# A change to a kernel

A Trainium2 kernel in Tile. Each change is traced through the code before it is run; then its result is given, and at the end why.

## The inputs

From the reference program:

~~~python
D_MODEL = 2048
BATCH = 1
SEQ = 256
DEPTH = 2
N_MIXERS = 2
CHUNK = 128
GMLP_EXPAND = 2
GMLP_WIDTH = GMLP_EXPAND * D_MODEL
GMLP_GROUPS = 16
GMLP_GROUP_DIM = GMLP_WIDTH // GMLP_GROUPS
SB_HEAD_DIM = 128
SB_HEADS = D_MODEL // SB_HEAD_DIM
SB_WIDTH = SB_HEADS * SB_HEAD_DIM
Q_BLOCK = 128
N_A = (DEPTH + 1) // 2
N_B = DEPTH // 2
EPS = 1e-6
kernel_name = "hybrid_gmlp_stickbreaking_trunk"
_drawn_inputs = setup_inputs
def setup_inputs(seed: int = 0) -> dict:
    key = jax.random.key(seed)
    ks = jax.random.split(key, 12)
    f32 = jnp.float32
    x = jax.random.normal(ks[0], (BATCH, SEQ, D_MODEL), f32)
    norm_g = 1.0 + 0.02 * jax.random.normal(ks[1], (DEPTH, D_MODEL), f32)
    a_w_in = jax.random.normal(ks[2], (N_A, D_MODEL, 3 * GMLP_WIDTH), f32) * D_MODEL ** -0.5
    a_v_norm_g = 1.0 + 0.02 * jax.random.normal(ks[3], (N_A, GMLP_WIDTH), f32)
    a_w_s = jax.random.normal(ks[4], (N_A, GMLP_GROUPS, CHUNK, CHUNK), f32) * (0.5 * CHUNK ** -0.5)
    a_b_s = 1.0 + 0.1 * jax.random.normal(ks[5], (N_A, GMLP_GROUPS, CHUNK), f32)
    a_w_out = jax.random.normal(ks[6], (N_A, GMLP_WIDTH, D_MODEL), f32) * GMLP_WIDTH ** -0.5
    b_w_in = jax.random.normal(ks[7], (N_B, D_MODEL, 4 * SB_WIDTH), f32) * D_MODEL ** -0.5
    b_w_out = jax.random.normal(ks[8], (N_B, SB_WIDTH, D_MODEL), f32) * SB_WIDTH ** -0.5
    final_g = 1.0 + 0.02 * jax.random.normal(ks[9], (D_MODEL,), f32)
    return {"x": x, "norm_g": norm_g, "a_w_in": a_w_in, "a_v_norm_g": a_v_norm_g,
            "a_w_s": a_w_s, "a_b_s": a_b_s, "a_w_out": a_w_out,
            "b_w_in": b_w_in, "b_w_out": b_w_out, "final_g": final_g}
def setup_inputs(seed=0):
    import zlib
    import numpy as np
    out = dict(_drawn_inputs(seed))
    spreads = {}
    factors = {'norm_g': 3.383, 'a_v_norm_g': 8.0, 'final_g': 2.786}
    for name, (base, spread) in spreads.items():
        noise = np.random.default_rng([zlib.crc32(name.encode()), seed]).standard_normal(out[name].shape)
        drawn = base * np.exp(spread * noise) if base else spread * noise
        out[name] = __import__('jax').numpy.asarray(drawn.astype(out[name].dtype))
    for name, factor in factors.items():
        out[name] = (out[name] * factor).astype(out[name].dtype)
    return out
~~~

## The kernel

This version passes the check below. Parts that the changes do not touch are left out, as marked.

~~~python
from contextlib import ExitStack
import concourse.bass as bass
import concourse.tile as tile
from concourse import mybir
from concourse.masks import make_identity
from concourse._compat import with_exitstack
F32 = mybir.dt.float32
F32R = mybir.dt.float32r
BF16 = mybir.dt.bfloat16
AF = mybir.ActivationFunctionType
ALU = mybir.AluOpType
# ... lines 12 to 19 stand in the diff
    nc = tc.nc
    PSUM = bass.MemoryType.PSUM
    NT, D = x.shape[1], x.shape[2]
    S = NT * P
    W = a_w_out.shape[0]
    G = wst.shape[1]
    GD = W // G
    H = D // P
    KD = D // P
    NC = D // CB
    NV = W // CB
    TPB = CB // P
    GPB = CB // GD
    QS = float(P) ** -0.5
    const = ctx.enter_context(tc.tile_pool(name="const", bufs=1))
    big = ctx.enter_context(tc.tile_pool(name="big", bufs=1))
    wraw = ctx.enter_context(tc.tile_pool(name="wraw", bufs=3))
    wspl = ctx.enter_context(tc.tile_pool(name="wspl", bufs=5))
    sraw = ctx.enter_context(tc.tile_pool(name="sraw", bufs=1))
    jk = ctx.enter_context(tc.tile_pool(name="jk", bufs=2))
    ps_acc = ctx.enter_context(tc.tile_pool(name="ps_acc", bufs=5, space=PSUM))
    ps_ms = ctx.enter_context(tc.tile_pool(name="ps_ms", bufs=3, space=PSUM))
    ident = const.tile([P, P], F32, name="ident")
    make_identity(nc, ident)
    half = const.tile([P, NT], F32, name="half")
    nc.vector.memset(half, -0.5)
    tbl = const.tile([P, NT], F32, name="tbl")
    nc.scalar.activation(tbl, half, AF.Gelu_apprx_tanh)
    warm = jk.tile([P, CB], BF16, tag="junk", name="warm")
    nc.vector.memset(warm, 0.0)
    for i in range(WARM):
        wps = ps_acc.tile([P, CB], F32, tag="acc", name=f"wps{i}")
        nc.tensor.matmul(wps, warm[:, 0:P], warm, start=True, stop=True)
    NG = 2 * KD
# ... lines 54 to 60 stand in the diff
        tot = const.tile([P, NT], F32, name=f"{name}_tot")
        nc.vector.tensor_reduce(tot, ssq[:, :, idx, 0:nparts], axis=mybir.AxisListType.X, op=ALU.add)
        ms = const.tile([P, NT], F32, name=f"{name}_ms")
        nc.vector.tensor_scalar(ms, tot, 1.0 / n, EPS, op0=ALU.mult, op1=ALU.add)
        r = const.tile([P, NT], F32, name=f"{name}_r")
        nc.gpsimd.tensor_tensor(r, ms, half, op=ALU.pow)
        return r
    def squares(h, c, layer, n):
        for t in range(NT):
            junk = jk.tile([P, CB], BF16, tag="junk", name=f"junk{layer}_{c}_{t}")
            nc.scalar.activation(junk[:, 0:n], h[:, t, c * CB:c * CB + n], AF.Square,
                                 accum_out=ssq[:, t, layer, c:c + 1])
    def cut(raw, n, name):
        hi = wspl.tile([P, 2, CB], F32R, tag="hi", name=f"{name}_hi")
        nc.scalar.copy(hi[:, 0:n], raw[:, 0:n])
        lo = wspl.tile([P, 2, CB], F32R, tag="lo", name=f"{name}_lo")
        nc.vector.tensor_sub(lo[:, 0:n], raw[:, 0:n], f(hi[:, 0:n]))
        return hi, lo
    def terms(acc, lh, ll, hi, lo, first, last):
        nc.tensor.matmul(acc, lh, hi, start=first, stop=False, skip_group_check=True)
        nc.tensor.matmul(acc, lh, lo, start=False, stop=False, skip_group_check=True)
        nc.tensor.matmul(acc, ll, hi, start=False, stop=last, skip_group_check=True)
    class Left:
        def __init__(self, hi, lo):
            self.hi, self.lo, self.s, self.ks = hi, lo, None, 0
        def part(self, k, t):
            sl = slice(t * P, (t + 1) * P)
            return self.hi[:, k, sl], self.lo[:, k, sl]
        def sums(self, ks, out, name):
# ... lines 90 to 101 stand in the diff
            nc.vector.tensor_sub(s2, s1, a11)
            nc.vector.tensor_sub(s4, a12, s2)
            for i, si in enumerate((s1, s2, s3, s4)):
                nc.scalar.copy(out[:, 0, i], si)
                nc.vector.tensor_sub(out[:, 1, i], si, f(out[:, 0, i]))
# ... lines 107 to 125 stand in the diff
            for g, (k0, n) in enumerate(self.groups):
                hi, lo = cut(b[g], n, f"{self.name}_{nm}{g}")
                for kk in range(n):
# ... lines 129 to 134 stand in the diff
                nc.vector.tensor_sub(into[g], b0[g], b1[g])
        def head(self):
            left = self.left
            self.b11, self.b12 = self.load(0, 0), self.load(0, 1)
            self.b22, self.b21 = self.load(1, 1), self.load(1, 0)
            self.a = self.bank("a")
            yield from self.block(self.b11, lambda k: left.part(k, 0), self.a, "p1", True)
            self.minus(self.b11, self.b12, self.b11)
            self.e = self.bank("e")
# ... lines 144 to 150 stand in the diff
                    pass
            a, e = self.a, self.e
            b = self.bank("b")
            nc.scalar.copy(b, a)
            es = jk.tile([P, CB], F32, tag="es", bufs=1, name=f"{self.name}_es")
            nc.scalar.copy(es, e)
            block(b11, lambda k: left.sum_part(1, k), b, "p6")
            c = self.bank("c")
            nc.scalar.copy(c, b)
            self.minus(b12, b22, b12)
            block(b21, lambda k: left.part(off + k, 0), a, "p2")
            nc.vector.tensor_add(b, b, es)
            block(b12, lambda k: left.sum_part(2, k), c, "p7")
            d = self.bank("d")
            nc.scalar.copy(d, c)
            self.minus(b11, b21, b11)
            block(b22, lambda k: left.sum_part(3, k), b, "p3")
            block(b11, lambda k: left.part(off + k, 1), d, "p4")
            nc.vector.tensor_add(c, c, es)
            self.banks = ((a, d), (b, c))
            if self.mid is not None:
                self.mid()
            for _ in self.column(0):
# ... lines 174 to 190 stand in the diff
        tail = pending.pop() if pending else iter(())
        for _ in pair.head():
            next(tail, None)
        flush(tail)
        pair.body()
        pending.append(pair.column(1))
# ... lines 197 to 206 stand in the diff
            nc.sync.dma_start(raw, src(k0, m))
            hi = wspl.tile([P, m, n], F32R, tag="hi", name=f"{name}_{k0}_hi")
            nc.scalar.copy(hi, raw)
            lo = wspl.tile([P, m, n], F32R, tag="lo", name=f"{name}_{k0}_lo")
            nc.vector.tensor_sub(lo, raw, f(hi))
# ... lines 212 to 218 stand in the diff
        def src(k0, n, j):
            n0 = (c0, c1)[j]
            return w3[:, k0:k0 + n, n0:n0 + CB]
        return src
    def block_of(w, n0, n):
        w3 = w.rearrange("(k p) n -> p k n", p=P)
        return lambda k0, m: w3[:, k0:k0 + m, n0:n0 + n]
    def transposed(pt, get):
        for j in range(2):
            for t in range(NT):
                nc.tensor.transpose(pt[:, j, t * P:(t + 1) * P], get(j, t), ident)
    def home(tag, shape, dtype, name):
        return big.tile(shape, dtype, tag=tag, name=name)
    x_hi = home("x_hi", [P, KD, S], F32R, "x0_hi")
    x_lo = home("x_lo", [P, KD, S], F32R, "x0_lo")
# ... lines 234 to 291 stand in the diff
        mixed = {}
        rv = None
        def mixing(b):
            vg = pa.tile([P, CB], F32, tag="vg", name=f"vg{b}")
            nc.gpsimd.dma_start(vg, a_v_norm_g[0:1, b * CB:(b + 1) * CB].to_broadcast([P, CB]))
            ws = pb.tile([P, GPB, P], F32, tag="ws", name=f"ws{b}")
            nc.gpsimd.dma_start(ws, wst[:, b * GPB:(b + 1) * GPB, :])
            nc.gpsimd.affine_select(ws, ws, pattern=[[0, GPB], [1, P]], compare_op=ALU.is_ge, fill=0.0,
                                    base=0, channel_multiplier=-1)
            wh = pb.tile([P, GPB, P], F32R, tag="wh", name=f"wh{b}")
            wl = pb.tile([P, GPB, P], F32R, tag="wl", name=f"wl{b}")
            nc.scalar.copy(wh, ws)
            nc.vector.tensor_sub(wl, ws, f(wh))
            mixed[b] = []
            for t in range(NT):
                vh = pb.tile([P, CB], F32R, tag="vh", name=f"vh{b}_{t}")
                vl = pb.tile([P, CB], F32R, tag="vl", name=f"vl{b}_{t}")
                vs = v[:, t, b * CB:(b + 1) * CB]
                nc.scalar.activation(vh, vs, AF.Identity, scale=rv[:, t:t + 1])
                nc.vector.scalar_tensor_tensor(vl, vs, rv[:, t:t + 1], f(vh), op0=ALU.mult, op1=ALU.subtract)
                mp = ps_ms.tile([P, CB], F32, tag="ms", name=f"mix{b}_{t}")
                for j in range(GPB):
                    o = mp[:, j * GD:(j + 1) * GD]
                    sl = slice(j * GD, (j + 1) * GD)
                    nc.tensor.matmul(o, wh[:, j, :], vh[:, sl], start=True, stop=False)
                    nc.tensor.matmul(o, wh[:, j, :], vl[:, sl], start=False, stop=False)
                    nc.tensor.matmul(o, wl[:, j, :], vh[:, sl], start=False, stop=True)
                ym = pa.tile([P, CB], F32, tag=f"ym{t}", bufs=2, name=f"ym{b}_{t}")
                nc.vector.tensor_mul(ym, mp, vg)
                mixed[b].append(ym)
# ... lines 322 to 328 stand in the diff
                    sl = slice(i * GD, (i + 1) * GD)
                    nc.vector.scalar_tensor_tensor(ym[:, sl], ym[:, sl], cols[:, NG + g:NG + g + 1], sg[:, sl],
                                                   op0=ALU.add, op1=ALU.mult)
            else:
                y = v[:, t, b * CB:(b + 1) * CB]
                nc.scalar.activation(y, bank, AF.Gelu_apprx_tanh, scale=r1[:, t:t + 1])
                nc.vector.tensor_mul(y, y, ym)
        def mid_gu(b):
            nonlocal rv
            if rv is None:
# ... lines 339 to 347 stand in the diff
    with ExitStack() as lo_:
        po = lo_.enter_context(tc.tile_pool(name="po", bufs=1))
        h = po.tile([P, NT, D], F32, name="h")
        nc.sync.dma_start(h, x)
# ... lines 352 to 358 stand in the diff
            transposed(pt, lambda j, t: h[:, t, (k2 * 2 + j) * P:(k2 * 2 + j + 1) * P])
            for j in range(2):
                k = k2 * 2 + j
                g = cols[:, KD + k:KD + k + 1]
# ... lines 363 to 390 stand in the diff
            squares(h, c, 2, CB)
# ... lines 392 to 413 stand in the diff
    keep = pd.tile([P, 2, P], F32, name="keep")
    nc.vector.memset(keep, 1.0)
    def causal(ap):
        nc.gpsimd.affine_select(ap, ap, pattern=[[0, 2], [1, P]], compare_op=ALU.is_gt, fill=0.0,
                                base=0, channel_multiplier=-1)
    causal(keep)
# ... lines 420 to 443 stand in the diff
            vl = pd.tile([P, CB], F32R, tag="vl", bufs=2, name=f"bvl{hg}")
            nc.scalar.activation(vh, bank, AF.Identity, scale=r2[:, 0:1])
            nc.vector.scalar_tensor_tensor(vl, bank, r2[:, 0:1], f(vh), op0=ALU.mult, op1=ALU.subtract)
            parts["v", hg] = None, vh, vl
        else:
# ... lines 449 to 460 stand in the diff
        for j in range(2):
            e = pr * 2 + j
            nc.tensor.matmul(A[:, j, :], kh[:, e, 0:P], qh[:, e, :], start=(j == 0), stop=False,
                             skip_group_check=True)
            nc.tensor.matmul(A[:, j, :], kh[:, e, 0:P], ql[:, e, :], start=False, stop=False,
                             skip_group_check=True)
            nc.tensor.matmul(A[:, j, :], kl[:, e, 0:P], qh[:, e, :], start=False, stop=True,
                             skip_group_check=True)
            nc.tensor.matmul(Bt[:, j, :], kf[:, e, :], qf[:, e, :], start=(j == 0), stop=True,
                             skip_group_check=True)
        az = pd.tile([P, SA + SB], F32, tag="az", name=f"az{n}")
        nc.scalar.activation(az[:, 0:SA], A.rearrange("p j t -> p (j t)"), AF.Abs)
        nc.scalar.activation(az[:, SA:], Bt.rearrange("p j t -> p (j t)"), AF.Abs)
        nc.scalar.activation(az, az, AF.Exp, scale=-1.0)
        nc.scalar.activation(az, az, AF.Ln, bias=1.0)
        sp = az
        spA = sp[:, 0:SA].rearrange("p (j t) -> p j t", j=2)
        spB = sp[:, SA:].rearrange("p (j t) -> p j t", j=2)
        nc.vector.scalar_tensor_tensor(sp[:, 0:SA], A.rearrange("p j t -> p (j t)"), 0.0, az[:, 0:SA],
                                       op0=ALU.max, op1=ALU.add)
        nc.vector.scalar_tensor_tensor(sp[:, SA:], Bt.rearrange("p j t -> p (j t)"), 0.0, az[:, SA:],
                                       op0=ALU.max, op1=ALU.add)
        nc.vector.tensor_mul(spA[:, :, 0:P], spA[:, :, 0:P], keep)
        nc.vector.tensor_mul(spB, spB, keep)
        sh = pd.tile([P, SA + SB], F32R, tag="sh", name=f"sh{n}")
# ... lines 486 to 491 stand in the diff
            nc.tensor.matmul(A[:, :, P:S], mones, part[:, SA:], start=False, stop=True,
# ... lines 493 to 509 stand in the diff
            cs = slice(e * P, (e + 1) * P)
            nc.tensor.matmul(O[:, j, :], vh[:, cs], ah[:, j, :], start=(j == 0), stop=False,
                             skip_group_check=True)
            nc.tensor.matmul(O[:, j, :], vl[:, cs], ah[:, j, :], start=False, stop=False,
                             skip_group_check=True)
            nc.tensor.matmul(O[:, j, :], vh[:, cs], al[:, j, :], start=False, stop=False,
                             skip_group_check=True)
            nc.tensor.matmul(O[:, j, P:S], vf[:, cs], aB[:, j, :], start=False, stop=True,
                             skip_group_check=True)
# ... lines 519 to 564 stand in the diff
    yl = Left(y_hi, y_lo)
    h = home("v", [P, NT, D], F32, "h2")
    nc.sync.dma_start(h, hs)
    CH = CB // 2
    blocks = [(c * CB, CB) for c in range(NC - 1)] + [(D - CB, CH), (D - CH, CH)]
    sqf = const.tile([P, NT, len(blocks)], F32, name="sqf")
    def finish(i, t, acc):
        n0, n = blocks[i]
        hs = h[:, t, n0:n0 + n]
        nc.vector.tensor_add(hs, acc, hs)
        junk = pe.tile([P, CB], BF16, tag="junk", bufs=2, name=f"junkf{i}_{t}")
        nc.scalar.activation(junk[:, 0:n], hs, AF.Square, accum_out=sqf[:, t, i:i + 1])
        nc.vector.tensor_mul(hs, hs, gf[:, n0:n0 + n])
    def store(t):
        tot = const.tile([P, 1], F32, name=f"nf_tot{t}")
        nc.vector.tensor_reduce(tot, sqf[:, t, :], axis=mybir.AxisListType.X, op=ALU.add)
        ms = const.tile([P, 1], F32, name=f"nf_ms{t}")
        nc.vector.tensor_scalar(ms, tot, 1.0 / D, EPS, op0=ALU.mult, op1=ALU.add)
        r = const.tile([P, 1], F32, name=f"nf_r{t}")
        nc.gpsimd.tensor_tensor(r, ms, half[:, 0:1], op=ALU.pow)
        for c in range(NC):
            sl = slice(c * CB, (c + 1) * CB)
            if c == 1:
                nc.scalar.activation(h[:, t, sl], h[:, t, sl], AF.Identity, scale=r)
            else:
# ... lines 590 to 596 stand in the diff
    m = 2 * CB // n
    last = []
    for k0 in range(0, H, m):
        raw = wraw.tile([P, m, n], F32, tag="raw", name=f"f{i}_{k0}_raw")
        nc.sync.dma_start(raw, block_of(b_w_out, n0, n)(k0, m))
        hi = wspl.tile([P, m, n], F32R, tag="hi", name=f"f{i}_{k0}_hi")
        nc.scalar.copy(hi, raw)
        lo = wspl.tile([P, m, n], F32R, tag="lo", name=f"f{i}_{k0}_lo")
        nc.vector.tensor_sub(lo, raw, f(hi))
        last.append((hi, lo))
    for t in range(NT):
        acc = ps_acc.tile([P, CB], F32, tag="acc", name=f"f{i}_acc{t}")
        for k in range(H):
            hi, lo = last[k // m]
            lh, ll = yl.part(k, t)
            terms(acc[:, 0:n], lh, ll, hi[:, k % m, :], lo[:, k % m, :], k == 0, k == H - 1)
        finish(i, t, acc[:, 0:n])
        store(t)
TCKW = {"schedule_with_timeline_sim": True}
_OUT = ((P, 2, 2048), "float32")
def kernel(x, norm_g, a_w_in, a_v_norm_g, a_w_s, a_b_s, a_w_out, b_w_in, b_w_out, final_g):
    import numpy as np
    import concourse.bacc as bacc
    from concourse.bass_utils import run_bass_kernel_spmd
    x, norm_g, a_w_s, a_b_s = (np.asarray(a) for a in (x, norm_g, a_w_s, a_b_s))
    d = x.shape[2]
    laid = {
        "x": x[0].reshape(2, P, d).transpose(1, 0, 2),
        "xt": x[0].T.reshape(d // P, P, 2 * P).transpose(1, 0, 2),
        "gcols": np.concatenate([norm_g.reshape(-1, P), a_b_s[0]]).T,
        "wst": a_w_s[0].transpose(2, 0, 1),
        "a_w_in": a_w_in[0], "a_v_norm_g": a_v_norm_g, "a_w_out": a_w_out[0],
        "b_w_in": b_w_in[0], "b_w_out": b_w_out[0], "final_g": final_g,
# ... lines 630 to 632 left out
    for name, a in laid.items():
        a = np.ascontiguousarray(a)
        arrays[f"in_{name}"] = a
        args.append(nc.dram_tensor(f"in_{name}", a.shape, mybir.dt.from_np(a.dtype), kind="ExternalInput").ap())
    args.append(nc.dram_tensor("out_0", _OUT[0], mybir.dt.from_np(np.dtype(_OUT[1])), kind="ExternalOutput").ap())
# ... lines 638 to 641 left out
~~~

## The check

Each version is built for the chip and then run in the instruction-level simulator with its race detector on. The run must end, and the outputs must be finite and agree with the reference within bounds. A version can fail by a data race, a semaphore race, a deadlock, NaN or inf, wrong values, a read of memory that it has not written, or a refusal by the build. The simulator fills memory that was never written with NaN and refuses most reads of bytes that still belong to an earlier tile. Tile gives a tile its slot at its first write; tiles of one tag take their slots in the order in which the code first writes them, while other ready work may be reordered; a deadlock over slots is found when the kernel is built.

## Change 1, to the kernel above

~~~diff
--- before.py
+++ after.py
@@ -12,8 +12,10 @@
 P = 128
 EPS = 1e-6
 CB = 512
-WARM = 10
-KS = 3
+WARM = 13
+KS_A = 4
+KS_GU = 3
+KS_B = 4
 @with_exitstack
 def trunk_kernel(ctx: ExitStack, tc: tile.TileContext, x, xt, gcols, wst, a_w_in, a_v_norm_g,
                  a_w_out, b_w_in, b_w_out, final_g, out):
@@ -54,7 +56,6 @@
     cols = const.tile([P, NG + G], F32, name="cols")
     nc.scalar.dma_start(cols, gcols)
     ssq = const.tile([P, NT, 3, NV], F32, name="ssq")
-    es = const.tile([P, CB], F32, name="es")
     def f(ap):
         return ap.bitcast(F32)
     def rstd(idx, nparts, n, name):
@@ -90,12 +91,12 @@
             full = []
             for i in range(2):
                 sl = slice(i * ks, (i + 1) * ks)
-                fl = sraw.tile([P, 4, S], F32, tag=f"b1{i + 1}_0", name=f"{name}_full{i}")
+                fl = sraw.tile([P, 4, S], F32, tag=f"b1{i + 1}_1", name=f"{name}_full{i}")
                 nc.vector.tensor_add(fl[:, 0:ks], f(self.hi[:, sl, :]), f(self.lo[:, sl, :]))
                 full.append(fl)
             a11, a12 = full[0][:, 0:ks, 0:P], full[1][:, 0:ks, 0:P]
             a21, a22 = full[0][:, 0:ks, P:S], full[1][:, 0:ks, P:S]
-            sm = [sraw.tile([P, 2, 4, P], F32, tag=f"b2{i + 1}_0", name=f"{name}_sm{i}") for i in range(2)]
+            sm = [sraw.tile([P, 2, 4, P], F32, tag=f"b2{i + 1}_1", name=f"{name}_sm{i}") for i in range(2)]
             s1, s2, s3, s4 = sm[0][:, 0, 0:ks], sm[0][:, 1, 0:ks], sm[1][:, 0, 0:ks], sm[1][:, 1, 0:ks]
             nc.vector.tensor_add(s1, a21, a22)
             nc.vector.tensor_sub(s3, a11, a21)
@@ -107,19 +108,28 @@
             self.s, self.ks = out, ks
         def sum_part(self, i, k):
             return self.s[:, 0, i, k, :], self.s[:, 1, i, k, :]
+    queue, wait = [], [0]
+    def tick(n):
+        wait[0] -= n
+        if wait[0] <= 0 and queue:
+            wait[0], work = queue.pop(0)
+            work()
+    def drain():
+        while queue:
+            queue.pop(0)[1]()
     class Pair:
-        def __init__(self, src, left, nk, name, evac, mid=None):
-            self.src, self.left, self.name, self.ks = src, left, name, left.ks
+        def __init__(self, src, left, nk, name, ks, evac, mid=None):
+            self.src, self.left, self.name, self.ks = src, left, name, ks
             self.evac, self.mid = evac, mid
-            self.rest = range(2 * left.ks, nk)
-            self.groups = [(k, min(2, left.ks - k)) for k in range(0, left.ks, 2)]
+            self.rest = [k for k in range(nk) if k >= 2 * left.ks or k % left.ks >= ks]
+            self.groups = [(k, min(2, ks - k)) for k in range(0, ks, 2)]
         def bank(self, nm):
             return ps_acc.tile([P, CB], F32, tag="acc", name=f"{self.name}_{nm}")
         def load(self, i, j):
             tiles = []
             for g, (k, n) in enumerate(self.groups):
                 raw = sraw.tile([P, n, CB], F32, tag=f"b{i + 1}{j + 1}_{g}", name=f"{self.name}_b{i}{j}_{g}")
-                nc.sync.dma_start(raw, self.src(i * self.ks + k, n, j))
+                nc.sync.dma_start(raw, self.src(i * self.left.ks + k, n, j))
                 tiles.append(raw)
             return tiles
         def block(self, b, part, acc, nm, first=False):
@@ -129,6 +139,7 @@
                     k = k0 + kk
                     lh, ll = part(k)
                     terms(acc, lh, ll, hi[:, kk, :], lo[:, kk, :], first and k == 0, k == self.ks - 1)
+                tick(1)
                 yield
         def minus(self, into, b0, b1):
             for g in range(len(self.groups)):
@@ -144,7 +155,7 @@
             yield from self.block(self.b11, lambda k: left.sum_part(0, k), self.e, "p5", True)
             self.minus(self.b11, self.b22, self.b11)
         def body(self):
-            left, off = self.left, self.ks
+            left, off = self.left, self.left.ks
             b11, b12, b22, b21 = self.b11, self.b12, self.b22, self.b21
             def block(*args):
                 for _ in self.block(*args):
@@ -174,17 +185,23 @@
                 pass
         def column(self, j):
             left, banks = self.left, self.banks[j]
-            for k0 in self.rest[::2]:
-                raw = wraw.tile([P, 2, CB], F32, tag="raw", name=f"{self.name}_{j}{k0}_raw")
-                nc.sync.dma_start(raw, self.src(k0, 2, j))
-                hi, lo = cut(raw, 2, f"{self.name}_{j}{k0}")
+            for i in range(0, len(self.rest), 2):
+                ks = self.rest[i:i + 2]
+                raw = wraw.tile([P, 2, CB], F32, tag="raw", name=f"{self.name}_{j}{ks[0]}_raw")
+                if ks[1] == ks[0] + 1:
+                    nc.sync.dma_start(raw, self.src(ks[0], 2, j))
+                else:
+                    for kk in range(2):
+                        nc.sync.dma_start(raw[:, kk:kk + 1], self.src(ks[kk], 1, j))
+                hi, lo = cut(raw, 2, f"{self.name}_{j}{ks[0]}")
                 for kk in range(2):
                     for t in range(NT):
-                        lh, ll = left.part(k0 + kk, t)
-                        terms(banks[t], lh, ll, hi[:, kk, :], lo[:, kk, :], False, k0 + kk == self.rest[-1])
-                if k0 + 1 == self.rest[-1]:
+                        lh, ll = left.part(ks[kk], t)
+                        terms(banks[t], lh, ll, hi[:, kk, :], lo[:, kk, :], False, ks[kk] == self.rest[-1])
+                if ks[1] == self.rest[-1]:
                     for t in range(NT):
                         self.evac(j, t, banks[t])
+                tick(2)
                 yield
     pending = []
     def run(pair):
@@ -197,10 +214,10 @@
     def flush(tail=None):
         for _ in tail if tail is not None else (pending.pop() if pending else ()):
             pass
-    def product(src, left, nk, name, n=CB, before=None):
+    def product(src, left, ks, name, n=CB, before=None):
         banks = [ps_acc.tile([P, CB], F32, tag="acc", name=f"{name}_acc{t}") for t in range(NT)]
         m = 2 * CB // n
-        for k0 in range(0, nk, m):
+        for k0 in ks[::m]:
             if before is not None:
                 before(k0)
             raw = wraw.tile([P, m, n], F32, tag="raw", name=f"{name}_{k0}_raw")
@@ -212,7 +229,9 @@
             for kk in range(m):
                 for t in range(NT):
                     lh, ll = left.part(k0 + kk, t)
-                    terms(banks[t][:, 0:n], lh, ll, hi[:, kk, :], lo[:, kk, :], k0 + kk == 0, k0 + kk == nk - 1)
+                    terms(banks[t][:, 0:n], lh, ll, hi[:, kk, :], lo[:, kk, :],
+                          k0 + kk == ks[0], k0 + kk == ks[-1])
+            tick(2)
         return [b[:, 0:n] for b in banks]
     def columns(w, c0, c1):
         w3 = w.rearrange("(k p) n -> p k n", p=P)
@@ -234,58 +253,70 @@
     left = Left(x_hi, x_lo)
     v = home("v", [P, NT, W], F32, "v")
     XC = 4
+    raws = ("b11_0", "b12_0", "b22_0", "b21_0")
+    w4 = a_w_in.rearrange("(k p) (c n) -> p k c n", p=P, n=CB)
+    xr = []
     def first(k):
-        if k % XC:
-            return
-        xr = wraw.tile([P, XC, S], F32, tag="raw", name=f"xr{k}")
-        nc.sync.dma_start(xr, xt[:, k:k + XC, :])
-        for i in range(XC):
-            g = cols[:, k + i:k + i + 1]
-            nc.scalar.activation(x_hi[:, k + i, :], xr[:, i, :], AF.Identity, scale=g)
-            nc.vector.scalar_tensor_tensor(x_lo[:, k + i, :], xr[:, i, :], g, f(x_hi[:, k + i, :]),
-                                           op0=ALU.mult, op1=ALU.subtract)
-    with ExitStack() as lv:
-        pv = lv.enter_context(tc.tile_pool(name="pv", bufs=1))
-        banks = [[ps_acc.tile([P, CB], F32, tag="acc", name=f"v0_acc{t}{j}") for t in range(NT)] for j in range(2)]
-        w4 = a_w_in.rearrange("(k p) (c n) -> p k c n", p=P, n=CB)
-        for k in range(KD):
-            first(k)
-            raw = wraw.tile([P, 2, CB], F32, tag="raw", name=f"v0_{k}_raw")
-            nc.sync.dma_start(raw, w4[:, k, NV:NV + 2, :])
-            hi, lo = cut(raw, 2, f"v0_{k}")
-            for j in range(2):
-                for t in range(NT):
-                    lh, ll = left.part(k, t)
-                    terms(banks[j][t], lh, ll, hi[:, j, :], lo[:, j, :], k == 0, k == KD - 1)
-        h = pv.tile([P, NT, D], F32, name="h0")
-        nc.sync.dma_start(h, x)
-        for c in range(NC):
-            squares(h, c, 0, CB)
-        r1 = rstd(0, NC, D, "n0")
-        left.sums(KS, home("xs", [P, 2, 4, KS, P], F32R, "xs0"), "s0")
+        if k % XC == 0:
+            xr.append(sraw.tile([P, XC, S], F32, tag=raws[k // XC], name=f"xr{k}"))
+            for i, n in ((0, 1), (1, XC - 1)) if k == 0 else ((0, XC),):
+                nc.sync.dma_start(xr[-1][:, i:i + n, :], xt[:, k + i:k + i + n, :])
+        g = cols[:, k:k + 1]
+        xk = xr[-1][:, k % XC, :]
+        nc.scalar.activation(x_hi[:, k, :], xk, AF.Identity, scale=g)
+        nc.vector.scalar_tensor_tensor(x_lo[:, k, :], xk, g, f(x_hi[:, k, :]), op0=ALU.mult, op1=ALU.subtract)
     def evac_v(b, t, bank):
         vs = v[:, t, b * CB:(b + 1) * CB]
         nc.scalar.activation(vs, bank, AF.Gelu_apprx_tanh, scale=r1[:, t:t + 1])
         junk = jk.tile([P, CB], BF16, tag="junk", name=f"junkv{b}_{t}")
         nc.scalar.activation(junk, vs, AF.Square, accum_out=ssq[:, t, 1, b:b + 1])
-    for j in range(2):
+    banks = [[ps_acc.tile([P, CB], F32, tag="acc", name=f"v0_acc{t}{j}") for t in range(NT)] for j in range(2)]
+    for k in range(KD // 2):
+        raw = wraw.tile([P, 2, CB], F32, tag="raw", name=f"v0_{k}_raw")
+        if k == 0:
+            for j in range(2):
+                nc.sync.dma_start(raw[:, j], w4[:, k, NV + j, :])
+            first(k)
+        else:
+            first(k)
+            nc.sync.dma_start(raw, w4[:, k, NV:NV + 2, :])
+        hi, lo = cut(raw, 2, f"v0_{k}")
+        for j in range(2):
+            for t in range(NT):
+                lh, ll = left.part(k, t)
+                terms(banks[j][t], lh, ll, hi[:, j, :], lo[:, j, :], k == 0, False)
+    for k in range(KD // 2, KD):
+        first(k)
+    left.sums(KS_A, home("xs", [P, 2, 4, KS_A, P], F32R, "xs0"), "s0")
+    for c in range(NC):
+        hc = sraw.tile([P, NT, CB], F32, tag=raws[c], name=f"h0_{c}")
+        nc.sync.dma_start(hc, x[:, :, c * CB:(c + 1) * CB])
         for t in range(NT):
-            evac_v(j, t, banks[j][t])
+            junk = jk.tile([P, CB], BF16, tag="junk", name=f"junk0_{c}_{t}")
+            nc.scalar.activation(junk, hc[:, t, :], AF.Square, accum_out=ssq[:, t, 0, c:c + 1])
+    r1 = rstd(0, NC, D, "n0")
+    def v_pair0(b):
+        p = Pair(columns(a_w_in, W + b * CB, W + (b + 1) * CB), left, KD, f"v{b}", KS_A,
+                 lambda j, t, bank: evac_v(b + j, t, bank))
+        return p
+    p0 = v_pair0(0)
+    p0.banks, p0.rest = banks, list(range(KD // 2, KD))
+    for _ in p0.column(0):
+        pass
+    pending.append(p0.column(1))
     for b in range(2, NV, 2):
-        run(Pair(columns(a_w_in, W + b * CB, W + (b + 1) * CB), left, KD, f"v{b}",
-                 lambda j, t, bank, b=b: evac_v(b + j, t, bank)))
-    NCH = 4
-    KC = W // P // NCH
-    yc = [None] * NCH
-    def make_yT(ci, tile_):
-        yc[ci] = tile_
-        for k2 in range(KC // 2):
-            pt = ps_ms.tile([P, 2, S], F32, tag="ms", name=f"yT{ci}_{k2}")
-            c0 = (ci * KC + k2 * 2) * P
-            transposed(pt, lambda j, t: v[:, t, c0 + j * P:c0 + (j + 1) * P])
-            sl = slice(k2 * 2, k2 * 2 + 2)
-            nc.scalar.copy(tile_[:, 0, sl, :], pt)
-            nc.vector.tensor_sub(tile_[:, 1, sl, :], pt, f(tile_[:, 0, sl, :]))
+        run(v_pair0(b))
+    yc = {}
+    def make_yT(k2, tile_):
+        yc[k2] = tile_
+        pt = ps_ms.tile([P, 2, S], F32, tag="ms", name=f"yT{k2}")
+        transposed(pt, lambda j, t: v[:, t, (k2 * 2 + j) * P:(k2 * 2 + j + 1) * P])
+        nc.scalar.copy(tile_[:, 0], pt)
+        nc.vector.tensor_sub(tile_[:, 1], pt, f(tile_[:, 0]))
+    def make_yTs(k2, tag, name):
+        all_ = home(tag, [P, 4, 2, 2, S], F32R, name)
+        for i in range(4):
+            make_yT(k2 + i, all_[:, i])
     with ExitStack() as lg:
         pa = lg.enter_context(tc.tile_pool(name="pa", bufs=1))
         pb = lg.enter_context(tc.tile_pool(name="pb", bufs=2))
@@ -322,7 +353,7 @@
         def evac_gu(b, j, t, bank):
             ym = mixed[b][t]
             if j == 0:
-                sg = pa.tile([P, CB], F32, tag=f"sg{t}", name=f"sg{b}_{t}")
+                sg = jk.tile([P, CB], F32, tag=f"sg{t}", name=f"sg{b}_{t}")
                 nc.scalar.activation(sg, bank, AF.Silu, scale=r1[:, t:t + 1])
                 for i in range(GPB):
                     g = b * GPB + i
@@ -339,9 +370,9 @@
                 rv = rstd(1, NV, W, "nv")
             mixing(b)
             if b == NV - 1:
-                make_yT(0, home("xs", [P, 2, KC, S], F32R, "yc0"))
+                make_yTs(0, "xs", "yc0")
         for b in range(NV):
-            run(Pair(columns(a_w_in, 2 * W + b * CB, b * CB), left, KD, f"gu{b}",
+            run(Pair(columns(a_w_in, 2 * W + b * CB, b * CB), left, KD, f"gu{b}", KS_GU,
                      lambda j, t, bank, b=b: evac_gu(b, j, t, bank), mid=lambda b=b: mid_gu(b)))
         flush()
     hs = ctx.enter_context(tc.tile_pool(name="hs", bufs=1, space=bass.MemoryType.DRAM)).tile([P, NT, D], F32, name="hs")
@@ -352,7 +383,7 @@
         class YLeft:
             def part(self, k, t):
                 sl = slice(t * P, (t + 1) * P)
-                return yc[k // KC][:, 0, k % KC, sl], yc[k // KC][:, 1, k % KC, sl]
+                return yc[k // 2][:, 0, k % 2, sl], yc[k // 2][:, 1, k % 2, sl]
         x1 = None
         def make_hT(k2):
             pt = ps_ms.tile([P, 2, S], F32, tag="ms", name=f"hT{k2}")
@@ -363,28 +394,30 @@
                 nc.scalar.activation(x1[:, 0, k, :], pt[:, j, :], AF.Identity, scale=g)
                 nc.vector.scalar_tensor_tensor(x1[:, 1, k, :], pt[:, j, :], g, f(x1[:, 0, k, :]),
                                                op0=ALU.mult, op1=ALU.subtract)
-        s1 = None
         def beside(c, k0):
-            nonlocal x1, s1
+            nonlocal x1
             if c == 0:
                 if k0 == 2:
-                    make_yT(1, home("x_hi", [P, 2, KC, S], F32R, "yc1"))
+                    make_yTs(4, "x_hi", "yc1")
                 elif k0 == 8:
-                    make_yT(2, home("x_lo", [P, 2, KC, S], F32R, "yc2"))
+                    make_yTs(8, "x_lo", "yc2")
                 elif k0 == 16:
-                    make_yT(3, po.tile([P, 2, KC, S], F32R, name="yc3"))
+                    for i in range(4):
+                        make_yT(12 + i, sraw.tile([P, 2, 2, S], F32R, tag=raws[i], name=f"yc3{i}"))
             elif k0 == 8:
                 if c == 1:
                     x1 = home("v", [P, 2, KD, S], F32R, "x1")
                 for k2 in range((c - 1) * TPB // 2, c * TPB // 2):
                     make_hT(k2)
-            elif k0 == 20 and c == 2:
-                s1 = po.tile([P, 2, 4, KS, P], F32R, name="xs1_")
+            if c == NC - 1 and k0 == W // P - 8:
                 left1.hi, left1.lo = x1[:, 0], x1[:, 1]
-                left1.sums(KS, s1, "s1")
+                left1.sums(KS_B, home("xs", [P, 2, 4, KS_B, P], F32R, "xs1"), "s1")
         left1 = Left(None, None)
         for c in range(NC):
-            acc = product(block_of(a_w_out, c * CB, CB), YLeft(), W // P, f"o{c}", before=lambda k0: beside(c, k0))
+            ks = list(range(W // P))
+            if c == NC - 1:
+                ks = ks[:8] + ks[-8:] + ks[8:-8]
+            acc = product(block_of(a_w_out, c * CB, CB), YLeft(), ks, f"o{c}", before=lambda k0: beside(c, k0))
             for t in range(NT):
                 hb = h[:, t, c * CB:(c + 1) * CB]
                 nc.vector.tensor_add(hb, acc[t], hb)
@@ -392,22 +425,18 @@
         for k2 in range((NC - 1) * TPB // 2, NC * TPB // 2):
             make_hT(k2)
         nc.sync.dma_start(hs, h)
-        xs1 = home("xs", [P, 2, 4, KS, P], F32R, "xs1")
-        nc.scalar.copy(xs1[:, 0], f(s1[:, 0]))
-        nc.vector.tensor_copy(xs1[:, 1], f(s1[:, 1]))
-        left1.s = xs1
     r2 = rstd(2, NC, D, "n1")
     r2q = const.tile([P, NT], F32, name="r2q")
     nc.vector.tensor_scalar_mul(r2q, r2, QS)
     yf = home("x_hi", [P, H, S], F32, "yf")
     l1 = ctx.enter_context(ExitStack())
     pd = l1.enter_context(tc.tile_pool(name="pd", bufs=1))
-    scr = pd.tile([P, 2, P], F32, name="scr")
+    scr = pd.tile([P, 2, P], F32, tag="az", name="scr")
     nu = pd.tile([P, P], F32R, name="nu")
     nc.gpsimd.memset(scr, -1.0)
     mones = pd.tile([P, P], F32R, name="mones")
     nc.vector.tensor_copy(mones, scr[:, 0, :])
-    scr2 = pd.tile([P, P], F32, name="scr2")
+    scr2 = pd.tile([P, P], F32, tag="sh", name="scr2")
     nc.gpsimd.affine_select(scr2, scr[:, 0, :], pattern=[[-1, P]], compare_op=ALU.is_ge, fill=0.0,
                             base=0, channel_multiplier=1)
     nc.vector.tensor_copy(nu, scr2)
@@ -420,24 +449,34 @@
     parts = {}
     def evac_qk(hg, j, t, bank):
         nm, r = (("q", r2q), ("k", r2))[j]
-        if t == 0:
-            parts[nm] = pd.tile([P, NT, CB], F32, tag="qk", bufs=2, name=f"{nm}{hg}")
-            if j == 0:
-                parts["s"] = home("x_lo", [P, 4, TPB, S], F32R, f"qks{hg}")
-        sb, sp = parts[nm], parts["s"]
-        nc.scalar.activation(sb[:, t, :], bank, AF.Identity, scale=r[:, t:t + 1])
+        sb = parts[nm, t] = jk.tile([P, CB], F32, tag=f"sg{t}", name=f"{nm}{hg}_{t}")
+        nc.scalar.activation(sb, bank, AF.Identity, scale=r[:, t:t + 1])
         if t == 0:
             return
-        full = pd.tile([P, TPB, P], F32, tag=f"{nm}f", name=f"{nm}f{hg}")
-        hi, lo = sp[:, 2 * j], sp[:, 2 * j + 1]
+        sbs = parts[nm, 0], sb
+        def turn(k2):
+            if j == 0 and k2 == 0:
+                parts["s"] = home("x_lo", [P, 6, TPB, P], F32R, f"qks{hg}")
+            if k2 == 0:
+                parts[nm, "full"] = pd.tile([P, TPB, P], F32, tag=f"{nm}f", name=f"{nm}f{hg}")
+            sp, full = parts["s"], parts[nm, "full"]
+            if j == 0:
+                hi, lo = (sp[:, 2 * i:2 * i + 2].rearrange("p a e t -> p (a e t)")
+                          .rearrange("p (e t) -> p e t", t=S) for i in range(2))
+            else:
+                hi, lo = sp[:, 4], sp[:, 5]
+            parts[nm, "of", hg] = full, hi, lo
+            pt = ps_ms.tile([P, 2, S], F32, tag="ms", name=f"{nm}Tp{hg}_{k2}")
+            transposed(pt, lambda i, t: sbs[t][:, (k2 * 2 + i) * P:(k2 * 2 + i + 1) * P])
+            sl = slice(k2 * 2, k2 * 2 + 2)
+            n = S if j == 0 else P
+            nc.scalar.copy(hi[:, sl, :], pt[:, :, 0:n])
+            nc.vector.tensor_sub(lo[:, sl, :], pt[:, :, 0:n], f(hi[:, sl, :]))
+            nc.vector.tensor_copy(full[:, sl, :], pt[:, :, P:S])
         for k2 in range(TPB // 2):
-            pt = ps_ms.tile([P, 2, S], F32, tag="ms", name=f"{nm}Tp{hg}_{k2}")
-            transposed(pt, lambda i, t: sb[:, t, (k2 * 2 + i) * P:(k2 * 2 + i + 1) * P])
-            sl = slice(k2 * 2, k2 * 2 + 2)
-            nc.scalar.copy(hi[:, sl, :], pt)
-            nc.vector.tensor_sub(lo[:, sl, :], pt, f(hi[:, sl, :]))
-            nc.vector.tensor_copy(full[:, sl, :], pt[:, :, P:S])
-        parts[nm, hg] = full, hi, lo
+            queue.append((1, lambda k2=k2: turn(k2)))
+        if j == 1 and hg % 2 == 1:
+            heads(hg)
     def evac_v1(hg, t, bank):
         if t == 0:
             vh = pd.tile([P, CB], F32R, tag="vh", bufs=2, name=f"bvh{hg}")
@@ -449,12 +488,14 @@
             vf = pd.tile([P, CB], F32, tag="vf", bufs=2, name=f"bvf{hg}")
             nc.scalar.activation(vf, bank, AF.Identity, scale=r2[:, 1:2])
             parts["v", hg] = (vf,) + parts["v", hg][1:]
+            if hg % 2 == 0:
+                heads(hg)
     SA = 2 * S
     SB = 2 * P
     def attention(hg, pr):
         n = f"{hg}_{pr}"
-        qf, qh, ql = parts["q", hg]
-        kf, kh, kl = parts["k", hg]
+        qf, qh, ql = parts["q", "of", hg]
+        kf, kh, kl = parts["k", "of", hg]
         vf, vh, vl = parts["v", hg]
         A = ps_ms.tile([P, 2, S], F32, tag="ms", name=f"zA{n}")
         Bt = ps_ms.tile([P, 2, P], F32, tag="ms", name=f"zB{n}")
@@ -486,6 +527,7 @@
         sl = pd.tile([P, SA + SB], F32R, tag="sl", name=f"sl{n}")
         nc.scalar.copy(sh, sp)
         nc.vector.tensor_sub(sl, sp, f(sh))
+        yield
         for part in (sh, sl):
             nc.tensor.matmul(A.rearrange("p j t -> p (j t)"), nu, part[:, 0:SA], start=False, stop=True,
                              skip_group_check=True)
@@ -493,17 +535,18 @@
                              skip_group_check=True)
             nc.tensor.matmul(Bt.rearrange("p j t -> p (j t)"), nu, part[:, SA:], start=False, stop=True,
                              skip_group_check=True)
-        a = pd.tile([P, SA + SB], F32, tag="a", name=f"a{n}")
+        a = pd.tile([P, SA + SB], F32, tag="az", name=f"a{n}")
         aA = a[:, 0:SA].rearrange("p (j t) -> p j t", j=2)
         aB = a[:, SA:].rearrange("p (j t) -> p j t", j=2)
         nc.scalar.activation(a[:, 0:SA], A.rearrange("p j t -> p (j t)"), AF.Exp)
         nc.scalar.activation(a[:, SA:], Bt.rearrange("p j t -> p (j t)"), AF.Exp)
         causal(aA[:, :, 0:P])
         causal(aB)
-        ah = pd.tile([P, 2, S], F32R, tag="ah", name=f"ah{n}")
-        al = pd.tile([P, 2, S], F32R, tag="al", name=f"al{n}")
+        ah = pd.tile([P, 2, S], F32R, tag="sh", name=f"ah{n}")
+        al = pd.tile([P, 2, S], F32R, tag="sl", name=f"al{n}")
         nc.scalar.copy(ah, aA)
         nc.vector.tensor_sub(al, aA, f(ah))
+        yield
         O = ps_ms.tile([P, 2, S], F32, tag="ms", name=f"O{n}")
         for j in range(2):
             e = pr * 2 + j
@@ -519,46 +562,55 @@
         e0 = hg * TPB + pr * 2
         nc.vector.tensor_copy(yf[:, e0:e0 + 2, :], O)
     def heads(hg):
-        for pr in range(TPB // 2):
-            attention(hg, pr)
-    def qk_pair(hg, mid=None):
-        return Pair(columns(b_w_in, hg * CB, D + hg * CB), left1, KD, f"qk{hg}",
-                    lambda j, t, bank: evac_qk(hg, j, t, bank), mid)
+        def steps():
+            for pr in range(TPB // 2):
+                yield from attention(hg, pr)
+            yield
+        it = steps()
+        for i in range(2 * 2 + 1):
+            queue.append((4, lambda: next(it)))
+        if hg == H // TPB - 1:
+            queue.append((1, gates_next))
+    def qk_pair(hg):
+        return Pair(columns(b_w_in, hg * CB, D + hg * CB), left1, KD, f"qk{hg}", KS_B,
+                    lambda j, t, bank: evac_qk(hg, j, t, bank))
     def v_pair(hg):
-        return Pair(columns(b_w_in, 2 * D + hg * CB, 2 * D + (hg + 1) * CB), left1, KD, f"bv{hg}",
+        return Pair(columns(b_w_in, 2 * D + hg * CB, 2 * D + (hg + 1) * CB), left1, KD, f"bv{hg}", KS_B,
                     lambda j, t, bank: evac_v1(hg + j, t, bank))
-    run(qk_pair(0))
-    run(v_pair(0))
-    run(qk_pair(1, lambda: heads(0)))
-    run(qk_pair(2, lambda: heads(1)))
-    run(v_pair(2))
-    run(qk_pair(3, lambda: heads(2)))
     l2 = ctx.enter_context(ExitStack())
     pe = y_hi = y_lo = None
     gates = {}
-    def mid_g():
+    def gates_next():
         nonlocal pe, y_hi, y_lo
-        heads(3)
         l1.close()
         pe = l2.enter_context(tc.tile_pool(name="pe", bufs=1))
         y_hi = home("x_lo", [P, H, S], F32R, "y_hi")
         y_lo = pe.tile([P, H, S], F32R, name="y_lo")
     def evac_g(hg, t, bank):
-        sg = gates[t] = pe.tile([P, CB], F32, tag=f"sg{t}", bufs=2, name=f"bsg{hg}_{t}")
+        sg = gates[t] = jk.tile([P, CB], F32, tag=f"sg{t}", name=f"bsg{hg}_{t}")
         nc.scalar.activation(sg, bank, AF.Silu, scale=r2[:, t:t + 1])
         if t == 0:
             return
-        for k2 in range(TPB // 2):
+        sgs = dict(gates)
+        def turn(k2):
             pt = ps_ms.tile([P, 2, S], F32, tag="ms", name=f"gT{hg}_{k2}")
-            transposed(pt, lambda j, t: gates[t][:, (k2 * 2 + j) * P:(k2 * 2 + j + 1) * P])
+            transposed(pt, lambda j, t: sgs[t][:, (k2 * 2 + j) * P:(k2 * 2 + j + 1) * P])
             e0 = hg * TPB + k2 * 2
             sl = slice(e0, e0 + 2)
             nc.vector.tensor_mul(yf[:, sl, :], pt, yf[:, sl, :])
             nc.scalar.copy(y_hi[:, sl, :], yf[:, sl, :])
             nc.vector.tensor_sub(y_lo[:, sl, :], yf[:, sl, :], f(y_hi[:, sl, :]))
+        for k2 in range(TPB // 2):
+            queue.append((1, lambda k2=k2: turn(k2)))
+    run(qk_pair(0))
+    run(v_pair(0))
+    run(qk_pair(1))
+    run(qk_pair(2))
+    run(v_pair(2))
+    run(qk_pair(3))
     for hg in (0, 2):
-        run(Pair(columns(b_w_in, 3 * D + hg * CB, 3 * D + (hg + 1) * CB), left1, KD, f"bg{hg}",
-                 lambda j, t, bank, hg=hg: evac_g(hg + j, t, bank), None if hg else mid_g))
+        run(Pair(columns(b_w_in, 3 * D + hg * CB, 3 * D + (hg + 1) * CB), left1, KD, f"bg{hg}", KS_B,
+                 lambda j, t, bank, hg=hg: evac_g(hg + j, t, bank)))
     flush()
     gf = pe.tile([P, D], F32, name="gf")
     nc.gpsimd.dma_start(gf, final_g.rearrange("(o d) -> o d", o=1).to_broadcast([P, D]))
@@ -590,7 +642,8 @@
                 nc.vector.tensor_scalar_mul(h[:, t, sl], h[:, t, sl], r)
             (nc.sync if c % 2 == 0 else nc.scalar).dma_start(out[:, t, sl], h[:, t, sl])
     for i, (n0, n) in enumerate(blocks[:-1]):
-        acc = product(block_of(b_w_out, n0, n), yl, H, f"f{i}", n)
+        acc = product(block_of(b_w_out, n0, n), yl, range(H), f"f{i}", n,
+                      before=lambda k0: drain() if k0 == 8 else None)
         for t in range(NT):
             finish(i, t, acc[t])
     i, (n0, n) = len(blocks) - 1, blocks[-1]
~~~

### Trace

1. Hunks in order.
- Constants: WARM 13, KS split into KS_A=4, KS_GU=3, KS_B=4; const `es` removed.
- `sums`: scratch moves to sraw tags `b11_1`, `b12_1`, `b21_1`, `b22_1`.
- `queue/tick/drain`; `Pair` takes its own `ks`, with `rest` as a list; `column` may load two separate rows.
- `product` takes a k list.
- v phase: x chunks and h0 in sraw `_0` tags; v pair 0 ends through `p0.column`.
- `make_yT` writes 4 KiB pieces; yc3 goes to sraw `_0` tags; `sg` moves to jk (bufs 2).
- o phase: k order changed for c=3; xs1 is written directly.
- pd: shared tags az/sh/sl; q/k turns, heads and gate turns go through the queue.
- f products call `drain` at k0==8.

2. Winograd with ks=3 under left.ks=4 (gu). `rest` = [3,7,8..15], 10 rows, 5 steps. `load` takes rows `i * self.left.ks + k`, giving 0..2 and 4..6; `body` uses off = 4. `sum_part(i,k)` with k<3 lies inside the 4 stored sums. Every k is covered once. The step (3,7) has two DMAs of [P,1,CB]; shapes match. For ks=4, rest = 8..15, 4 steps.

3. v start. The loop k=0..7 accumulates four banks with `start` at k==0 from `w4[:, k, NV:NV+2]`, columns 4096 and 4608. `p0.banks, p0.rest = banks, list(range(KD // 2, KD))` continues with columns W and W+CB, stopping at 15. Is x_hi[8..15] written? `for k in range(KD // 2, KD): first(k)` comes first. r1 is made before `p0.column(0)`. The tags raws[c] held xr chunks whose readers precede the hc writes in code. PSUM: column(1) holds 2 of 5 acc banks, head adds a and e, then the tail's last step frees 2 before b, c, d. It fits.

4. Home `xs`: xs0, yc0, xs1, all 16 KiB. yc0 is written in `mid` of gu7, after the last `sum_part` use. Could xs1 overwrite yc0 while c=3 needs it? ks = 0..7, 24..31, 8..23, so k0 runs 0,2,4,6,24: `left1.sums` is called at 24, after all yc[0..3] reads. It reads x1 k 0..7, made at c=1 and c=2. Start is at k=0, stop at 23. Its scratch is in `_1` tags, while yc3 occupies `b11_0` and the other `_0` tags. No slot cycle.

5. yT timing. At c=0, k0=2, yc[4..7] are written (needed from k=8); at 8, yc[8..11] (k=16); at 16, yc[12..15] (k=24). x1 takes `v` at c=1, after every transpose read of v.

6. Queue simulation. Each B pair ticks: head 4×(1, tail 2), body 10×1, column(0) 4×2. `tick` runs at most one work item per call.
- qk0 end: q0a; v0 head: q0b, then k0a; body: k0b.
- v0 column(0) end: heads0 step 0, wait 4. qk1 head: steps 1 and 2; body tick 1: step 3; tick 5: step 4.
- q1a at qk1's end, q1b in qk2's head, then k1a; body: k1b, heads1 steps 0, 1, 2 at ticks 2, 6, 10; column(0): step 3 at its second tick, step 4 at the fourth.
- v2 head: q2a, q2b, k2a; body: k2b; column end: vh2 written, heads2 step 0.
- qk3: remaining heads2, then q3a.
- bg0: q3b, k3a, k3b, heads3 steps 0..3, then step 4 at the end.
- bg2 head: gates_next, g0a, g0b, g1a; body g1b; end g2a.
- Final flush: g2b, g3a.

7. Slots against that order. vh/vl/vf have bufs 2: vh2 needs heads0 coded (done in qk1), vh3 needs heads1 (done in qk2). `sg{t}` has 2 slots: q1 is after the q0 turns, k1 after k0, g0 after q3, g1 after k3, g2 after g0, g3 after g1. Each third write follows its predecessor's readers. `x_lo`: q1a comes after heads0 by FIFO order, likewise later ones, and y_hi after heads3.

8. Do f0 reads precede their y writes? y_hi e 0..7 come from g0 and g1, written in bg2. After f0's k0=0, `tick(2)` runs g3b; drain at k0==8 would catch any remainder. `pe` exists before `gf`, since gates_next ran in bg2's head.

9. Attention generator. Two yields each, two heads pairs, one final yield: five nexts, matching `range(2 * 2 + 1)`. ps_ms needs A, Bt, O = 3 slots, and FIFO keeps turns out of the middle. Tag az: `a` is first written after `tensor_sub(sl, sp, ...)`. ah/al are written after the nu/mones matmuls read sh/sl. The next az follows the O matmuls reading aB. All orders close.

10. q/k layout. `sp` is [P,6,4,128]; `sp[:, 0:2]` flattens to 1024 and reads as 4×256 for q hi, 2:4 for lo, slots 4 and 5 for k as [4,128]. Attention uses only `kh[:, e, 0:P]`, and the second half through `kf`. Nothing unwritten is read.

11. Space, bytes per partition. big 81920; wraw 12288; wspl 40960; sraw 8×4096 = 32768; jk 2048+2048+8192 = 12288; const with 32-byte padding about 1536. Sum 181760. With pa+pb: 10240+14336 gives 206336. With pd: az, sh, sl 9216, nu/mones 1024, keep 1024, qf/kf 4096, v tiles 12288 = 27648, giving 209408. With pe: 16384+8192+2048 gives 208384. The Trainium skill puts the usable amount at about 208 KiB; the largest leaves about 3,400.

12. Engines: transposes and matmuls write PSUM, ScalarE and VectorE read it. GpSimd gets only SBUF operands (`causal(aB)`, scr). `rv` is made in mid of gu0, after v6's tail is flushed. Names used before definition (`heads`, `gates_next`) are looked up when called, after definition. F32R copies are produced by ScalarE/VectorE writes, as elsewhere.

13. Numerics: four-row blocks in place of three add slightly more cancellation; splits into hi and lo are kept, so the drift should stay small.

14. No fault was found. The riskiest new access is xs1 landing on yc0 during c=3, closed by `ks = ks[:8] + ks[-8:] + ks[8:-8]` with the sums at k0 = 24. The queue timing comes next, closed by the count in steps 6 to 8. The forecast is a pass, with remaining doubt in pool space and scheduler slot behaviour.

Verdict before the run: it passes the check (chance of passing: 87 in 100).

### Result

The version passed the check. It also gave the right result on a Trainium2 chip.

## Why change 1 passed

A near version deadlocked:

~~~text
DeadlockException: Deadlock detected!
Tile h2_9232 (needed by I-9233, InstDMACopy from kernel.py::622) is waiting for a slot of tag 'v' of pool 'big' (bufs=1); all of that tag's slots are held by x1_5097.
Tile qks1_7006 (needed by I-7014, InstTensorCopy from kernel.py::472) is waiting for a slot of tag 'x_lo' of pool 'big' (bufs=1); all of that tag's slots are held by qks0_6277.
Tile zB0_1_7081 (needed by I-7085, InstMatmult from kernel.py::506) is waiting for a slot of tag 'ms' of pool 'ps_ms' (bufs=3); all of that tag's slots are held by qTp1_0_7009, qTp1_1_7044, zA0_1_7080.
[cut]
~~~

From that version to this one (the hunks that bear on the fault; 6 others are left out):

~~~diff
--- before.py
+++ after.py
@@ -110,13 +109,13 @@
         def sum_part(self, i, k):
             return self.s[:, 0, i, k, :], self.s[:, 1, i, k, :]
-    later = []
-    def after(n, work):
-        later.append([n, work])
-    def tick():
-        for entry in list(later):
-            entry[0] -= 1
-            if entry[0] <= 0:
-                later.remove(entry)
-                entry[1]()
+    queue, wait = [], [0]
+    def tick(n):
+        wait[0] -= n
+        if wait[0] <= 0 and queue:
+            wait[0], work = queue.pop(0)
+            work()
+    def drain():
+        while queue:
+            queue.pop(0)[1]()
     class Pair:
         def __init__(self, src, left, nk, name, ks, evac, mid=None):
@@ -451,21 +450,23 @@
     def evac_qk(hg, j, t, bank):
         nm, r = (("q", r2q), ("k", r2))[j]
-        if t == 0:
-            parts[nm] = pd.tile([P, NT, CB], F32, tag="qk", name=f"{nm}{hg}")
-            if j == 0:
-                parts["s"] = home("x_lo", [P, 8, TPB, P], F32R, f"qks{hg}")
-        sb, sp = parts[nm], parts["s"]
-        nc.scalar.activation(sb[:, t, :], bank, AF.Identity, scale=r[:, t:t + 1])
+        sb = parts[nm, t] = jk.tile([P, CB], F32, tag=f"sg{t}", name=f"{nm}{hg}_{t}")
+        nc.scalar.activation(sb, bank, AF.Identity, scale=r[:, t:t + 1])
         if t == 0:
             return
-        if j == 0:
-            hi, lo = (sp[:, 2 * i:2 * i + 2].rearrange("p a e t -> p (a e t)").rearrange("p (e t) -> p e t", t=S)
-                      for i in range(2))
-        else:
-            hi, lo = sp[:, 4], sp[:, 5]
-        full = f(sp[:, 6 + j])
+        sbs = parts[nm, 0], sb
         def turn(k2):
+            if j == 0 and k2 == 0:
+                parts["s"] = home("x_lo", [P, 6, TPB, P], F32R, f"qks{hg}")
+            if k2 == 0:
+                parts[nm, "full"] = pd.tile([P, TPB, P], F32, tag=f"{nm}f", name=f"{nm}f{hg}")
+            sp, full = parts["s"], parts[nm, "full"]
+            if j == 0:
+                hi, lo = (sp[:, 2 * i:2 * i + 2].rearrange("p a e t -> p (a e t)")
+                          .rearrange("p (e t) -> p e t", t=S) for i in range(2))
+            else:
+                hi, lo = sp[:, 4], sp[:, 5]
+            parts[nm, "of", hg] = full, hi, lo
             pt = ps_ms.tile([P, 2, S], F32, tag="ms", name=f"{nm}Tp{hg}_{k2}")
-            transposed(pt, lambda i, t: sb[:, t, (k2 * 2 + i) * P:(k2 * 2 + i + 1) * P])
+            transposed(pt, lambda i, t: sbs[t][:, (k2 * 2 + i) * P:(k2 * 2 + i + 1) * P])
             sl = slice(k2 * 2, k2 * 2 + 2)
             n = S if j == 0 else P
@@ -474,6 +475,7 @@
             nc.vector.tensor_copy(full[:, sl, :], pt[:, :, P:S])
         for k2 in range(TPB // 2):
-            after(1 + k2, lambda k2=k2: turn(k2))
-        parts[nm, hg] = full, hi, lo
+            queue.append((1, lambda k2=k2: turn(k2)))
+        if j == 1 and hg % 2 == 1:
+            heads(hg)
     def evac_v1(hg, t, bank):
         if t == 0:
@@ -487,10 +489,12 @@
             nc.scalar.activation(vf, bank, AF.Identity, scale=r2[:, 1:2])
             parts["v", hg] = (vf,) + parts["v", hg][1:]
+            if hg % 2 == 0:
+                heads(hg)
     SA = 2 * S
     SB = 2 * P
     def attention(hg, pr):
         n = f"{hg}_{pr}"
-        qf, qh, ql = parts["q", hg]
-        kf, kh, kl = parts["k", hg]
+        qf, qh, ql = parts["q", "of", hg]
+        kf, kh, kl = parts["k", "of", hg]
         vf, vh, vl = parts["v", hg]
         A = ps_ms.tile([P, 2, S], F32, tag="ms", name=f"zA{n}")
@@ -558,31 +562,23 @@
         e0 = hg * TPB + pr * 2
         nc.vector.tensor_copy(yf[:, e0:e0 + 2, :], O)
-    def heads(hg, done=None):
+    def heads(hg):
         def steps():
             for pr in range(TPB // 2):
                 yield from attention(hg, pr)
             yield
-            if done is not None:
-                done()
         it = steps()
-        def go():
-            if next(it, it) is not it:
-                after(3, go)
-        go()
-    def qk_pair(hg, mid=None):
+        for i in range(2 * 2 + 1):
+            queue.append((4, lambda: next(it)))
+        if hg == H // TPB - 1:
+            queue.append((1, gates_next))
+    def qk_pair(hg):
         return Pair(columns(b_w_in, hg * CB, D + hg * CB), left1, KD, f"qk{hg}", KS_B,
-                    lambda j, t, bank: evac_qk(hg, j, t, bank), mid)
+                    lambda j, t, bank: evac_qk(hg, j, t, bank))
     def v_pair(hg):
         return Pair(columns(b_w_in, 2 * D + hg * CB, 2 * D + (hg + 1) * CB), left1, KD, f"bv{hg}", KS_B,
                     lambda j, t, bank: evac_v1(hg + j, t, bank))
-    run(qk_pair(0))
-    run(v_pair(0))
-    run(qk_pair(1, lambda: heads(0)))
-    run(qk_pair(2, lambda: heads(1)))
-    run(v_pair(2))
-    run(qk_pair(3, lambda: heads(2)))
     l2 = ctx.enter_context(ExitStack())
     pe = y_hi = y_lo = None
-    gates, turns = {}, []
+    gates = {}
     def gates_next():
         nonlocal pe, y_hi, y_lo
@@ -608,11 +602,14 @@
             nc.vector.tensor_sub(y_lo[:, sl, :], yf[:, sl, :], f(y_hi[:, sl, :]))
         for k2 in range(TPB // 2):
-            if pe is None:
-                turns.append(lambda k2=k2: turn(k2))
-            else:
-                after(1 + k2, lambda k2=k2: turn(k2))
+            queue.append((1, lambda k2=k2: turn(k2)))
+    run(qk_pair(0))
+    run(v_pair(0))
+    run(qk_pair(1))
+    run(qk_pair(2))
+    run(v_pair(2))
+    run(qk_pair(3))
     for hg in (0, 2):
         run(Pair(columns(b_w_in, 3 * D + hg * CB, 3 * D + (hg + 1) * CB), left1, KD, f"bg{hg}", KS_B,
-                 lambda j, t, bank, hg=hg: evac_g(hg + j, t, bank), None if hg else (lambda: heads(3, gates_next))))
+                 lambda j, t, bank, hg=hg: evac_g(hg + j, t, bank)))
     flush()
     gf = pe.tile([P, D], F32, name="gf")
~~~

The easiest place to break is tag `x_lo` of pool `big`, which has one slot. The q1 turn first writes `qks1` there, and both halves of `attention` for hg 0 read `qks0` through `qh`, `ql`, `kh`, `kl`.

In the near version `tick` counted all entries of `later` down together. `heads(0)` started in `mid` of qk1 and took one step every three ticks. After q1's evacuation, `after(1 + k2, ...)` fired before the step that opens the second half. That matches the message: `qTp1_0` and `qTp1_1` hold two `ms` slots, `zA0_1` the third. `zB0_1` waits for `ms`, `qks1` waits for `qks0`, and `qks0` is still needed by the hg 0, pr 1 matmuls, of which those into `Bt` stand behind `zB0_1`. The copies that would release the `qTp1` tiles need `qks1`. The `h2` line looks like a consequence.

Here `queue.pop(0)` keeps strict order. `if hg % 2 == 0: heads(hg)` queues `heads(0)` in `evac_v1`, ahead of q1's turns, and all five `next(it)` entries run in order. For odd hg, `heads` is queued behind its own k turns and ahead of the next q turns. The rule comes from the code and the message: one-slot tags need the old tile's readers issued before a new writer whose source tiles occupy slots those readers need.

The trace in hindsight. The forecast was right. Step 6 with step 7's "q1a comes after heads0 by FIFO order" decided it, and step 9's "FIFO keeps turns out of the middle" covers the `ms` slots that the near version ran out of. Recounting the ticks gives the same order: `heads(0)` step 4 at body tick 5 of qk1, q1a at that pair's end, `gates_next` in bg2's head. The byte totals also recount: 181760, 206336, 209408 and 208384.

Step 14 put the `xs1` reuse first, though the near version's failure lay in the queue order it ranked next. Step 13 was a judgement without a bound; the pass settles it for these inputs. It also settles the build doubts about pool space and slots.

To carry over. When deferred work is moved between timers and a queue in a Tile kernel, list the firing order and check, for each one-slot tag, that every reader of the old tile is issued before the new tile's first write. Check also that the writer's PSUM source tiles do not hold the slots those readers need.
